# A change to a kernel

A Trainium2 kernel in raw Bass. Each change is traced through the code before it is run; then its result is given, and at the end why.

## The inputs

From the reference program:

~~~python
D_MODEL = 1024
BATCH = 1
SEQ = 256
DEPTH = 2
HEAD_DIM = 64
NSA_Q_HEADS = 6
NSA_KV_HEADS = 2
NSA_HPG = NSA_Q_HEADS // NSA_KV_HEADS
NSA_WIDTH = NSA_Q_HEADS * HEAD_DIM
N_BRANCH = 3
NSA_KV_COLS = N_BRANCH * 2 * NSA_KV_HEADS * HEAD_DIM
CMP_BLOCK = 32
CMP_STRIDE = 16
CMP_HIDDEN = 64
SEL_BLOCK = 64
SEL_TOP_N = 16
WINDOW = 512
FORCE_SCORE = 1.0e4
GLA_HEADS = 6
GLA_DK = 32
GLA_DV = 64
GLA_WIDTH = GLA_HEADS * GLA_DV
GLA_GATE_RANK = 16
GLA_GATE_NORM = 16.0
GLA_CHUNK = 64
POOL_WINDOWS = (2, 4, 8, 16)
POOL_GROUPS = 4
POOL_GROUP = 64
POOL_WIDTH = POOL_GROUPS * POOL_GROUP
MIX_WIDTH = NSA_WIDTH + GLA_WIDTH + POOL_WIDTH
SPLIT_SIZES = (NSA_WIDTH, NSA_KV_COLS, NSA_Q_HEADS * N_BRANCH,
               GLA_HEADS * GLA_DK, GLA_HEADS * GLA_DK, GLA_WIDTH, GLA_GATE_RANK, GLA_WIDTH,
               POOL_WIDTH)
P_IN = sum(SPLIT_SIZES)
D_FF = 4 * D_MODEL
ROPE_THETA = 500000.0
ROPE_DIM = HEAD_DIM // 4
Q_BLOCK = 128
SEL_Q_BLOCK = 32
LN_EPS = 1e-5
CONV_A = 4
def setup_inputs(seed=0):
    out = dict(first_inputs(seed))
    for name, value in second_inputs(seed + 1).items():
        if name != "x":
            out[name + "_2"] = value
    return out
def setup_inputs(seed=0):
    import zlib
    import numpy as np
    out = dict(_drawn_inputs(seed))
    spreads = {}
    factors = {'gla_b_gate': 8.0,
     'gla_norm_g': 8.0,
     'pool_scale': 8.0,
     'l0_lru_b_a_2': 39.829,
     'l0_lru_b_x_2': 8.0,
     'l0_ffn_conv_b_2': 5.399,
     'l1_ssm_conv_b_2': 7.753,
     'l1_ffn_conv_b_2': 8.0,
     'cmp_pos': 4.088}
    for name, (base, spread) in spreads.items():
        noise = np.random.default_rng([zlib.crc32(name.encode()), seed]).standard_normal(out[name].shape)
        drawn = base * np.exp(spread * noise) if base else spread * noise
        out[name] = __import__('jax').numpy.asarray(drawn.astype(out[name].dtype))
    for name, factor in factors.items():
        out[name] = (out[name] * factor).astype(out[name].dtype)
    return out
~~~

## The kernel

This version passes the check below. Parts that the changes do not touch are left out, as marked.

~~~python
from contextlib import ExitStack
import numpy as np
import concourse.bass as bass
from concourse import mybir
P = 128
F32 = mybir.dt.float32
F16 = mybir.dt.float16
ALU = mybir.AluOpType
ACT = mybir.ActivationFunctionType
AX_X = mybir.AxisListType.X
D = 1024
KT = D // P
S = 256
DEPTH = 2
META = 16
T = S + META
HD = 64
# ... lines 18 to 23 left out
FT2 = D_FF2 // P
SWA_J = 8
SWA_WINDOW = 128
SSM_TILES = 16
SSM_G = 8
# ... lines 29 to 34 left out
SLOT = 2048
MISC = 512
RAW = 4
SPLIT = 4
# ... lines 39 to 44 stand in the diff
    gk0, gv0 = gq0 + 192, gq0 + 384
    glr0 = gv0 + 384
# ... lines 47 to 50 left out
    run = lambda a, n: list(range(a, a + n))
    tiles = [kv(0, 0), kv(1, 0), kv(2, 0), q(0), q(1), q(2), kv(0, 1), kv(1, 1), kv(2, 1)]
# ... lines 53 to 60 left out
def griffin_tiles():
    run = lambda a, n: list(range(a, a + n))
    gate0, xr0, q0, k0, v0 = 0, D, 2 * D, 3 * D, 3 * D + 128
    tiles = [run(xr0 + 128 * i, 128) for i in range(8)]
# ... lines 65 to 67 left out
def mamba_tiles():
    run = lambda a, n: list(range(a, a + n))
    z0, x0, b0, c0, dt0 = 0, 2048, 4096, 5120, 6144
    tiles = [run(dt0, 32)]
# ... lines 72 to 78 stand in the diff
    out = []
    for i in range(FT2):
# ... lines 81 to 83 left out
    rows = [(g * NSA_J + j) * HD + i for j in range(NSA_J) for g in range(2) for i in range(HD)]
    return rows + list(range(384, 1024))
def griffin_mix_rows():
    rows = list(range(D))
    return rows + [D + (g * SWA_J + j) * HD + i for j in range(SWA_J) for g in range(2) for i in range(HD)]
def stream_items():
    items = []
    for l in range(DEPTH):
        items.append(("product", f"in1_{l}", KT, [len(t) for t in nsa_gla_pool_tiles()]))
# ... lines 93 to 98 left out
    items.append(("matrix", "lru", 2048))
    items.append(("product", "out_g", 16, [P] * KT))
# ... lines 101 to 112 stand in the diff
        slots.append(dict(name=name, at=at, width=width, first_k=first_k, ks=ks, tiles=tiles, release=None))
        at += width
        return len(slots) - 1
    for kind, name, *rest in stream_items():
        if kind == "matrix":
            matrices[name] = slot(name, rest[0])
            continue
        kt, widths = rest
        steps = []
        i = 0
        while i < len(widths):
            pair = [i]
            if i + 1 < len(widths):
                pair.append(i + 1)
            cols = sum(widths[j] for j in pair)
            for k0 in range(0, kt, 8):
                ks = min(8, kt - k0)
# ... lines 130 to 137 stand in the diff
    def add(self, name, width):
        self.at[name] = self.n
# ... lines 140 to 173 left out
PAR = parameter_columns()
CON = constant_columns()
SLOPES = [2.0 ** (-8.0 * (h + 1) / (2 * SWA_J)) for h in range(2 * SWA_J)]
def constants():
# ... lines 178 to 184 left out
    half = HD // 8
# ... lines 186 to 231 left out
    put("ssd_causal", np.where(r[None, :] >= r[:, None], 0.0, MASKED))
# ... lines 233 to 239 stand in the diff
        if prod and s["first_k"] + s["ks"] == prod["kt"]:
# ... lines 241 to 244 left out
    with ExitStack() as ctx:
        def sb(name, cols):
            return ctx.enter_context(nc.sbuf_tensor(name, [P, cols], F32))[:, :]
        def sem(name):
            return ctx.enter_context(nc.semaphore(name))
        raw = sb("raw", RAW * SLOT)
        high = ctx.enter_context(nc.sbuf_tensor("high", [P, SPLIT * SLOT], F16))[:, :]
        low = ctx.enter_context(nc.sbuf_tensor("low", [P, SPLIT * SLOT], F16))[:, :]
        misc = sb("misc", DEPTH * MISC)
        par = sb("par", PAR.n)
# ... lines 255 to 257 left out
        m_all = sb("m", KT * T).rearrange("p (k t) -> p k t", t=T)
        sq_all = sb("sq", KT * T).rearrange("p (k t) -> p k t", t=T)
# ... lines 260 to 263 left out
        arena = sb("arena", ARENA)
        psum = ctx.enter_context(nc.psum_tensor("psum", [P, 8, 512], F32))
        def bank(b, lo=0, hi=512, rows=slice(0, P)):
            return psum[rows, b, lo:hi]
        def shaped(ap, *dims):
            if len(dims) == 1:
                return ap
            names = "abc"[:len(dims)]
            return ap.rearrange(f"p ({' '.join(names)}) -> p {' '.join(names)}", **dict(zip(names, dims)))
# ... lines 273 to 280 left out
        def C(name, lo, hi, rows=slice(0, P)):
            return con[rows, CON[name] + lo:CON[name] + hi]
        def pcol(name, i, rows=slice(0, P)):
            return par[rows, PAR[name] + i:PAR[name] + i + 1]
        ident = C("ident", 0, P)
        h1 = h_all[:, :, META:T]
        eps_ln, eps_rms = C("eps", 0, 1), C("eps", 1, 2)
        def over(ap, n):
            return ap.unsqueeze(1).to_broadcast([ap.shape[0], n] + list(ap.shape[1:]))
        def along(ap, n):
            return ap.unsqueeze(len(ap.shape)).to_broadcast(list(ap.shape) + [n])
# ... lines 292 to 301 left out
        flat3 = lambda a: a.rearrange("p a b -> p (a b)")
# ... lines 303 to 315 left out
        (xr, gg, qt, kv_t, rg, ig, la, a_sc, th, gmix_a, v_swa) = carve(
            [(8, T), (8, T), (8, T), (3, T), (8, T), (8, T), (8, T), (8, T), (8, T), (8, T), (3, P)])
# ... lines 318 to 326 left out
        (xbc, z_t, b_tok, prev, seg, e2, cd, dtt, dts, y_rs, aneg) = carve(
# ... lines 328 to 333 stand in the diff
            if q < 2:
                return buf[rows, 0:3:2, :], shaped(bank(GLA_BANKS[q], rows=rows), 2, S)
            return buf[rows, 1, :], bank(GLA_BANKS[q], 0, S, rows)
        slot_full = [sem(f"slot_full{i}") for i in range(RAW)]
        high_ready, split_ready = sem("high_ready"), sem("split_ready")
        xh_ready, x_ready = sem("xh_ready"), sem("x_ready")
        fh_ready, params_scaled = sem("fh_ready"), sem("params_scaled")
        ya_high, y_split, xr_high, xr_split, tb_high, tb_split = sem("ya_high"), sem("y_split"), sem("xr_high"), sem("xr_split"), sem("tb_high"), sem("tb_split")
        ym_high, m_scaled, zy_normed = sem("ym_high"), sem("m_scaled"), sem("zy_normed")
        slot_free = sem("slot_free")
        tile_done = sem("tile_done")
        evacuated = [sem(f"evacuated{i}") for i in range(GB)]
# ... lines 346 to 348 left out
        sq_ready, sums_done, root_ready = sem("sq_ready"), sem("sums_done"), sem("root_ready")
# ... lines 350 to 354 left out
        cmp_scored, cmp_shifted, cmp_exped, cmp_ready, cmp_turned, ptc_ready = (
            sem("cmp_scored"), sem("cmp_shifted"), sem("cmp_exped"), sem("cmp_ready"), sem("cmp_turned"), sem("ptc_ready"))
        scores_done, scores_max, attn_exp, attn_p, p_turned, pt_ready, pv_done, mix_out = (
            sem("scores_done"), sem("scores_max"), sem("attn_exp"), sem("attn_p"), sem("p_turned"), sem("pt_ready"), sem("pv_done"), sem("mix_out"))
        gk_done, gk_biased, gk_logged, bcum_ready, decays_ready, gla_in, kend_ready = (
            sem("gk_done"), sem("gk_biased"), sem("gk_logged"), sem("bcum_ready"), sem("decays_ready"), sem("gla_in"), sem("kend_ready"))
        kend_turned, kend_tok_ready, a_done, a_masked, ds_done, s_ready, o_done, o_squared, o_sums, o_rstd, gla_mixed = (
            sem("kend_turned"), sem("kend_tok_ready"), sem("a_done"), sem("a_masked"), sem("ds_done"), sem("s_ready"),
            sem("o_done"), sem("o_squared"), sem("o_sums"), sem("o_rstd"), sem("gla_mixed"))
# ... lines 364 to 370 stand in the diff
        sw_scored, sw_max, sw_exp, sw_p, sw_turned, sw_pt, sw_pv, sw_out = (
            sem("sw_scored"), sem("sw_max"), sem("sw_exp"), sem("sw_p"), sem("sw_turned"), sem("sw_pt"), sem("sw_pv"), sem("sw_out"))
        dt_logged, cs_ready, dt_w, dtt_done, dtt_ready = (
            sem("dt_logged"), sem("cs_ready"), sem("dt_w"), sem("dtt_done"), sem("dtt_ready"))
        x_turned, xdt_ready, b_turned, b_ready = sem("x_turned"), sem("xdt_ready"), sem("b_turned"), sem("b_ready")
        cs_spread, seg_ready, ssd_exp, mt_ready, cd_ready, y_done, y_out, prev_ready, zy_ready, zy_sq, zy_sums, zy_rstd, y_ready = (
            sem("cs_spread"), sem("seg_ready"), sem("ssd_exp"), sem("mt_ready"), sem("cd_ready"), sem("y_done"), sem("y_out"),
            sem("prev_ready"), sem("zy_ready"), sem("zy_sq"), sem("zy_sums"), sem("zy_rstd"), sem("y_ready"))
        block = ctx.enter_context(nc.Block())
        class Tell:
            def __init__(self, eng, chain):
                self.eng, self.chain, self.counts, self.last = eng, chain, {}, None
            def __call__(self, ins, sem=None, value=None, n=1):
                sem = self.chain if sem is None else sem
                ins.then_inc(sem, n)
                self.counts[sem.name] = self.counts.get(sem.name, 0) + n
                self.last = (sem, self.counts[sem.name] if value is None else value)
# ... lines 388 to 394 stand in the diff
                eng.wait_ge(tile_done if kind == "tile" else slot_free, n)
        def ready_steps(name):
            prod = products[name]
# ... lines 398 to 400 left out
        def _(sp):
# ... lines 402 to 421 left out
        def _(pe):
            def await_slot(i):
                pe.wait_ge(split_ready, i + 1)
            def split_matmul(out, i, lo, hi, x, start, stop, rows=slice(0, P)):
                at = (i % SPLIT) * SLOT
                w_hi, w_lo = high[rows, at + lo:at + hi], low[rows, at + lo:at + hi]
# ... lines 428 to 453 stand in the diff
                    for step in steps[:ahead]:
                        for j in step[1]:
                            after(j)
                for step in steps[ahead:]:
# ... lines 458 to 470 stand in the diff
                            mm.then_inc(slot_free, 1)
                        if after and k == kt - 1:
                            after(j)
            def sum_squares(norm, k, n):
                pe.wait_ge(sq_ready, 8 * norm + k + 1)
# ... lines 476 to 478 left out
            def layer_norm(name, m):
                first = products[name]["first"]
                def mean(k):
# ... lines 482 to 723 left out
            def swa_values(b):
                c, g, half = SWA_BATCHES[b]
# ... lines 726 to 741 left out
                for k, (k0, kn) in enumerate(chunks):
# ... lines 743 to 753 stand in the diff
                        at = (3 * ci + v) * 32
                        mm = pe.transpose(bank(7, at, at + 32, slice(0, n)), dts[0:32, v, t0:t0 + n], C("ident", 0, 32, slice(0, 32)))
                mm.then_inc(dtt_done, 1)
                pe.wait_ge(conv_act, FT2 + 32)
                for ci, (t0, n) in enumerate(CHUNKS):
                    if ci == 0:
                        pe.wait_ge(dtt_ready, 1)
                    else:
                        pe.wait_ge(y_out, 8 * ci)
                    for i in range(4):
                        for t in range(4):
                            mm = pe.transpose(bank(4 + i, t * P, t * P + P, slice(0, n)), xbc[:, 4 * i + t, t0:t0 + n], ident)
# ... lines 766 to 780 stand in the diff
                        mm.then_inc(cs_spread, 1)
                    def outputs(g):
                        q = 8 * ci + g
# ... lines 784 to 791 stand in the diff
                            out = bank(4 + q % 2, (h // 2) * n, (h // 2) * n + n, o)
                            mm = pe.matmul(out, xdt[0:n, head * HD:head * HD + HD], seg[0:n, q % 2, h, 0:n], start=True, stop=(ci == 0))
                            if ci:
                                mm = pe.matmul(out, prev[:, head * HD:head * HD + HD], cd[:, q % 2, h, 0:n], start=False, stop=True)
                        if ci < 2:
                            mm = pe.matmul(bank(6 + q % 2, 0, 256), b_tok[0:n, g, :], xw[0:n, g * 256:g * 256 + 256], start=True, stop=True)
                        mm.then_inc(y_done, 1)
                    for g in range(9):
                        if g < 8:
# ... lines 801 to 806 stand in the diff
                        pe.wait_ge(zy_rstd, g - 3)
# ... lines 808 to 827 left out
        def _(act):
            tell = Tell(act, act_chain)
            def done(g):
# ... lines 831 to 846 stand in the diff
                        evac(t)
# ... lines 848 to 853 stand in the diff
                        wait(k)
# ... lines 855 to 988 left out
            def pre_norm(n, held=None):
# ... lines 990 to 998 left out
                high_x(sq_all, lambda k: act.wait_ge(u_ready, 8 * (n // 2) + k + 1))
            def out_product(name):
                first = products[name]["first"]
                def evac(t):
# ... lines 1003 to 1009 stand in the diff
                up = products[f"up2_{l}"]["first"]
                def gelu(i):
                    act.wait_ge(*evac_value(up + 2 * i))
                    tell(act.activation(cg[:, i % 2, :], cg[:, i % 2, :], ACT.Gelu_apprx_tanh), conv_act)
                def last_tap(t):
                    i, half = divmod(t, 2)
                    g, buf = up + t, (cg, cu)[half]
# ... lines 1017 to 1023 stand in the diff
                product(f"up2_{l}", last_tap)
                gelu(FT2 - 1)
                return out_product(f"down2_{l}")
            def griffin():
                first = products["in_g"]["first"]
                def evac(t):
# ... lines 1030 to 1041 stand in the diff
                product("in_g", evac)
                act.wait_ge(conv_done, 1)
# ... lines 1044 to 1050 left out
                for n in range(16):
                    act.wait_ge(lru_done, n + 1)
                    dst = (rg if n < 8 else ig)[:, n % 8, :]
# ... lines 1054 to 1104 left out
            def mamba():
# ... lines 1106 to 1115 left out
                def silu(i):
                    act.wait_ge(*evac_value(first + 1 + i))
                    tell(act.activation(xbc[:, i, :], xbc[:, i, :], ACT.Silu), conv_act)
                def evac(t):
                    if t == 0:
                        return softplus()
                    i, g = t - 1, first + t
# ... lines 1123 to 1136 stand in the diff
                for ci, (t0, n) in enumerate(CHUNKS):
# ... lines 1138 to 1145 stand in the diff
                            act.wait_ge(seg_ready, q + 1)
                            if q - 8 >= 2:
                                act.wait_ge(cd_ready, q - 8 - 1)
                                act.wait_ge(prev_ready, min(q - 1, 16))
                            act.activation(e2[:, q % 2], shaped(bank(2 + q % 2), 4, P), ACT.Exp)
# ... lines 1151 to 1156 stand in the diff
                    tell(act.activation(dst, xbc[:, 2 * g:2 * g + 2, :], ACT.Square), zy_sq)
                def high_y(g):
# ... lines 1159 to 1188 left out
            second_ffn(1)
            root_of_mean(11, T, eps_rms)
# ... lines 1191 to 1203 stand in the diff
                        evac(t)
# ... lines 1205 to 1210 stand in the diff
                    n = src.shape[2]
                    tell(dve.tensor_tensor(x_lo[:, k, 0:n], src[:, k, :], x_hi[:, k, 0:n], ALU.subtract), x_ready)
            def residual(name, n):
                first = products[name]["first"]
                def add(t):
# ... lines 1216 to 1223 stand in the diff
                tell(dve.reciprocal(rstd[:, 0:n], root[:, 0:n]))
                tell.settle()
            def layer_norm(m, which, l, held):
                dve.wait_ge(mean_done, m + 1)
                tell.settle()
                for k in range(0, KT, 2):
                    pair = m_all[:, k:k + 2, 0:S]
# ... lines 1231 to 1233 left out
                def low(k):
# ... lines 1235 to 1387 left out
            def post_norm(n, name):
                inverse_root(4 + n, T)
                for k in range(0, KT, 2):
# ... lines 1391 to 1393 left out
                    tell(dve.tensor_tensor(h_all[:, k:k + 2, :], h_all[:, k:k + 2, :], m_all[:, k:k + 2, :], ALU.add), h2_ready, n=2)
# ... lines 1395 to 1405 stand in the diff
                act0 = (0, FT2 + 32)[l]
# ... lines 1407 to 1409 left out
                def other_taps(t):
                    i, half = divmod(t, 2)
# ... lines 1412 to 1486 left out
            def swa_weigh(b):
                c, g, half = SWA_BATCHES[b]
                nk = SWA_KEYS[c]
                heads = 4 if c < 2 else 1
                st = sm[:, b % 2]
# ... lines 1492 to 1496 left out
                if c < 2:
                    s = s_at[b % 2][:, :, 0:nk]
                    tell(dve.tensor_tensor(s, s, along(st[:, 0, 0:heads], nk), ALU.mult), sw_p)
# ... lines 1500 to 1513 stand in the diff
                    tell(dve.tensor_scalar(dl, dt, aneg[r32, 0:1], -1.0, ALU.mult, ALU.mult))
# ... lines 1515 to 1520 left out
                def evac(t):
# ... lines 1522 to 1524 left out
                    if i == 16:
                        dve.wait_ge(ssd_end, 1)
                        tell(dve.tensor_tensor(w, dt, dl, ALU.mult), dt_w)
# ... lines 1528 to 1533 stand in the diff
                    for i in range(4):
                        dve.wait_ge(x_turned, 4 * ci + i + 1)
                        src = shaped(bank(4 + i, rows=rows), 8, HD)
                        ins = dve.tensor_tensor(shaped(xdt[rows, 512 * i:512 * i + 512], 8, HD), src, along(dtt[rows, ci, 0, 8 * i:8 * i + 8], HD), ALU.mult)
# ... lines 1538 to 1543 stand in the diff
                        if g >= 2:
                            dve.wait_ge(y_done, q - 1)
# ... lines 1546 to 1549 left out
                    def scores(g):
# ... lines 1551 to 1564 stand in the diff
                        for i in range(2):
                            t = xbc[:, 2 * g + i, t0:t0 + n]
# ... lines 1567 to 1580 stand in the diff
                def low_y(g):
# ... lines 1582 to 1618 left out
        def _(pool):
# ... lines 1620 to 1670 left out
            for ci, (t0, n) in enumerate(CHUNKS):
                if ci == 0:
                    continue
                for g in range(SSM_G):
                    q = 8 * ci + g
                    pool.wait_ge(ssd_exp, q + 1)
                    if g >= 2 or ci > 1:
# ... lines 1678 to 1683 stand in the diff
    out = np.zeros((a.shape[0], len(cols)), np.float32)
    at = [i for i, c in enumerate(cols) if c is not None]
# ... lines 1686 to 1689 left out
    return v.transpose(1, 0)
# ... lines 1691 to 1697 stand in the diff
            w = w[rows]
        prod = products[name]
        for i, pair, k0, ks in prod["steps"]:
            cols = [c for j in pair for c in tiles[j]]
            part = _columns_of(w[k0 * P:(k0 + ks) * P], cols).reshape(ks, P, len(cols)).transpose(1, 0, 2)
            stream[:, slots[i]["at"]:slots[i]["at"] + slots[i]["width"]] = part.reshape(P, -1)
    def put_matrix(name, parts):
        at = slots[matrices[name]]["at"]
# ... lines 1706 to 1712 left out
        for which in range(2):
# ... lines 1714 to 1722 left out
    put_product("in_g", x["l0_w_in_2"], griffin_tiles())
# ... lines 1724 to 1729 stand in the diff
        put_product(f"down2_{l}", x[f"l{l}_ffn_w_down_2"], straight_tiles(KT))
    return stream, np.concatenate(small, 1)
def lay_out_parameters(x):
    par = np.zeros((P, PAR.n), np.float32)
# ... lines 1734 to 1766 left out
def kernel(**inputs):
# ... lines 1768 to 1781 left out
    args = [nc.dram_tensor(n, a.shape, F32, kind="ExternalInput").ap() for n, a in arrays.items()]
    args.append(nc.dram_tensor("out_t", (P, KT, S), F32, kind="ExternalOutput").ap())
# ... lines 1784 to 1787 left out
~~~

## The check

Each version is built for the chip and then run in the instruction-level simulator with its race detector on. The run must end, and the outputs must be finite and agree with the reference within bounds. A version can fail by a data race, a semaphore race, a deadlock, NaN or inf, wrong values, a read of memory that it has not written, or a refusal by the build. The simulator fills memory that was never written with NaN and refuses most reads of bytes that still belong to an earlier tile.

## Change 1, to the kernel above

~~~diff
--- before.py
+++ after.py
@@ -39,6 +39,7 @@
 W_SCALE = 256.0
 GLA_BANKS = [4, 7, 2, 3]
 GB = 4
+BESIDE = {"in_z": (0, 1)}
 def nsa_gla_pool_tiles():
     q0, kv0, gate0 = 0, 384, 384 + 768
     gq0 = gate0 + 18
@@ -72,7 +73,9 @@
     tiles += [run(x0 + 128 * i, 128) for i in range(16)]
     tiles += [run(b0 + 128 * i, 128) for i in range(8)]
     tiles += [run(c0 + 128 * i, 128) for i in range(8)]
-    return tiles + [run(z0 + 128 * i, 128) for i in range(16)]
+    return tiles
+def gate_tiles():
+    return straight_tiles(SSM_TILES)
 def straight_tiles(n):
     return [list(range(P * i, P * i + P)) for i in range(n)]
 def ffn2_up_tiles():
@@ -101,12 +104,14 @@
     items.append(("product", "up2_0", KT, [P] * (2 * FT2)))
     items.append(("product", "down2_0", FT2, [P] * KT))
     items.append(("product", "in_m", KT, [len(t) for t in mamba_tiles()]))
+    items.append(("product", "in_z", KT, [P] * SSM_TILES))
     items.append(("product", "out_m", SSM_TILES, [P] * KT))
     items.append(("product", "up2_1", KT, [P] * (2 * FT2)))
     items.append(("product", "down2_1", FT2, [P] * KT))
     return items
 def plan_stream():
     slots, products, matrices = [], {}, {}
+    banks, nth, previous = [], [], []
     at, tile = 0, 0
     def slot(name, width, first_k=0, ks=0, tiles=()):
         nonlocal at
@@ -130,8 +135,15 @@
                 steps.append((slot(name, ks * cols, k0, ks, tuple(pair)), pair, k0, ks))
             i += len(pair)
         products[name] = dict(first=tile, kt=kt, widths=widths, steps=steps)
+        for j in range(len(widths)):
+            beside = BESIDE.get(name, range(GB))
+            bank = beside[j % len(beside)]
+            before = [t for t, b in enumerate(banks) if b == bank]
+            banks.append(bank)
+            nth.append(len(before) + 1)
+            previous.append(before[-1] if before else None)
         tile += len(widths)
-    return slots, products, matrices, at
+    return slots, products, matrices, at, (banks, nth, previous)
 class Columns:
     def __init__(self):
         self.n, self.at = 0, {}
@@ -233,7 +245,7 @@
     put("eps", np.tile([LN_EPS, RMS_EPS], (P, 1)))
     return c
 def two_stacks(nc, stream, small, params, consts, x_t, meta_t, out_t):
-    slots, products, matrices, stream_width = plan_stream()
+    slots, products, matrices, stream_width, (BANK, NTH, PREVIOUS) = plan_stream()
     freed = 0
     for s in slots:
         prod = products.get(s["name"])
@@ -328,6 +340,9 @@
             [(32, T), (SSM_TILES, T), (SSM_G, P), (2048,), (2, 4, P), (2, 4, P), (2, 4, P), (3, 3, 32), (6, T), (2, T), (2,)])
         ym_hi, ym_lo = halves(flat3(z_t), SSM_TILES, T)
         xdt = m_flat[:, 0:2048]
+        groups = lambda buf: shaped(buf.rearrange("p a b c -> p (a b c)")[:, 0:SSM_G * 4 * META], SSM_G, 4, META)
+        seg_all = groups(seg)
+        cs_diag = flat3(y_rs)[0:32, 0:SSM_G * 4 * META]
         xw = sq_all.rearrange("p k t -> p (k t)")[:, 0:2048]
         def gla_out(buf, q):
             rows = slice(64 * (q % 2), 64 * (q % 2) + 64)
@@ -364,7 +379,8 @@
         pool_in, pooled, pool_done, pool_mixed = sem("pool_in"), sem("pooled"), sem("pool_done"), sem("pool_mixed")
         relu_ready, f_ready = sem("relu_ready"), sem("f_ready")
         conv_acc, conv_done, conv_act = sem("conv_acc"), sem("conv_done"), sem("conv_act")
-        lru_softplus, ssd_end = sem("lru_softplus"), sem("ssd_end")
+        lru_softplus, ssd_end, gates_act = sem("lru_softplus"), sem("ssd_end"), sem("gates_act")
+        diag_ready = sem("diag_ready")
         lru_done, lru_gated, lru_log, lru_exp, lru_root, lru_a2, lru_out = (
             sem("lru_done"), sem("lru_gated"), sem("lru_log"), sem("lru_exp"), sem("lru_root"), sem("lru_a2"), sem("lru_out"))
         v2_turned, v2_ready = sem("v2_turned"), sem("v2_ready")
@@ -388,7 +404,7 @@
             def settle(self):
                 self.eng.wait_ge(*self.last)
         def evac_value(g):
-            return evacuated[g % GB], g // GB + 1
+            return evacuated[BANK[g]], NTH[g]
         def freed_by_pe(eng, i):
             if i >= 0:
                 kind, n = slots[i]["release"]
@@ -428,26 +444,35 @@
                 pe.matmul(out, w_hi, x[0], start=start, stop=False)
                 pe.matmul(out, w_hi, x[1], start=False, stop=False)
                 return pe.matmul(out, w_lo, x[0], start=False, stop=stop)
+            def bank_free(g):
+                if PREVIOUS[g] is not None:
+                    pe.wait_ge(*evac_value(PREVIOUS[g]))
+            def tile(name, step, k, j, rhs, n):
+                prod = products[name]
+                slot, pair, k0, _ = step
+                widths, g, w = prod["widths"], prod["first"] + j, prod["widths"][j]
+                at = (k - k0) * sum(widths[t] for t in pair) + sum(widths[t] for t in pair if t < j)
+                return split_matmul(bank(BANK[g], 0, n, slice(0, w)), slot, at, at + w, rhs(k), start=(k == 0), stop=(k == prod["kt"] - 1))
+            def single_tile(name, j, rhs, n):
+                step = products[name]["steps"][j // 2]
+                await_slot(step[0])
+                bank_free(products[name]["first"] + j)
+                for k in range(KT):
+                    mm = tile(name, step, k, j, rhs, n)
+                mm.then_inc(tile_done, 1)
             def product(name, rhs, ready, n, after=None):
                 prod = products[name]
-                first, kt, widths, steps = prod["first"], prod["kt"], prod["widths"], prod["steps"]
-                def columns(step, k, j):
-                    _, pair, k0, _ = step
-                    return (k - k0) * sum(widths[t] for t in pair) + sum(widths[t] for t in pair if t < j)
-                def tile(step, k, j):
-                    g, w, at = first + j, widths[j], columns(step, k, j)
-                    return split_matmul(bank(g % GB, 0, n, slice(0, w)), step[0], at, at + w, rhs(k), start=(k == 0), stop=(k == kt - 1))
+                first, kt, steps = prod["first"], prod["kt"], prod["steps"]
                 ahead = 2 if steps[0][3] == steps[1][3] == kt else 0
                 for step in steps[:ahead]:
                     await_slot(step[0])
                     for j in step[1]:
-                        if first + j >= GB:
-                            pe.wait_ge(*evac_value(first + j - GB))
+                        bank_free(first + j)
                 for k in range(kt if ahead else 0):
                     ready(k)
                     for step in steps[:ahead]:
                         for j in step[1]:
-                            mm = tile(step, k, j)
+                            mm = tile(name, step, k, j, rhs, n)
                             if k == kt - 1:
                                 mm.then_inc(tile_done, 1)
                 if ahead and after:
@@ -458,13 +483,12 @@
                     i, pair, k0, ks = step
                     await_slot(i)
                     for j in pair:
-                        g = first + j
-                        if k0 == 0 and g >= GB:
-                            pe.wait_ge(*evac_value(g - GB))
+                        if k0 == 0:
+                            bank_free(first + j)
                         for k in range(k0, k0 + ks):
                             if j == 0:
                                 ready(k)
-                            mm = tile(step, k, j)
+                            mm = tile(name, step, k, j, rhs, n)
                         if k == kt - 1:
                             mm.then_inc(tile_done, 1)
                         elif j == pair[-1]:
@@ -743,11 +767,28 @@
                     mm = pe.matmul(bank(0, 0, heads * P, slice(g * HD, g * HD + HD)), v_swa[0:kn, k, g * HD:g * HD + HD],
                                    pt_sw[0:kn, k, 0:heads * P], start=(k == 0), stop=(k == len(chunks) - 1))
                 mm.then_inc(sw_pv, 1)
+            def first_chunk():
+                n = META
+                for g in range(SSM_G):
+                    pe.matmul(bank(3, g * n, g * n + n, slice(0, n)), xbc[:, 16 + g, 0:n], xbc[:, 24 + g, 0:n], start=True, stop=True)
+                pe.wait_ge(diag_ready, 1)
+                pe.matmul(bank(2), C("mean", 0, P, slice(0, 32)), cs_diag, start=True, stop=True).then_inc(cs_spread, SSM_G)
+                pe.wait_ge(mt_ready, SSM_G)
+                for head in range(4 * SSM_G):
+                    g, h = divmod(head, 4)
+                    pe.matmul(bank(4, head // 2 * n, head // 2 * n + n, slice(64 * (h % 2), 64 * (h % 2) + 64)),
+                              xdt[0:n, head * HD:head * HD + HD], seg_all[0:n, g, h, :], start=True, stop=True)
+                for g in range(SSM_G):
+                    mm = pe.matmul(bank((5, 6, 7, 2)[g // 2], 256 * (g % 2), 256 * (g % 2) + 256), b_tok[0:n, g, :],
+                                   xw[0:n, g * 256:g * 256 + 256], start=True, stop=True)
+                mm.then_inc(y_done, SSM_G)
             def mamba():
                 product("in_m", x_at, operand_ready(8), T)
                 first = products["in_m"]["first"]
                 for t in range(GB):
-                    pe.wait_ge(*evac_value(first + 48 - t))
+                    pe.wait_ge(*evac_value(first + 32 - t))
+                for j in range(2):
+                    single_tile("in_z", j, x_at, T)
                 pe.wait_ge(dt_w, 1)
                 for ci, (t0, n) in enumerate(CHUNKS):
                     for v in range(3):
@@ -766,15 +807,21 @@
                         mm.then_inc(x_turned, 1)
                     if ci < 2:
                         for g in range(SSM_G):
-                            mm = pe.transpose(bank(g // 4, (g % 4) * P, (g % 4) * P + P, slice(0, n)), xbc[:, 16 + g, t0:t0 + n], ident)
+                            mm = pe.transpose(bank(2 + g // 4, (g % 4) * P, (g % 4) * P + P, slice(0, n)), xbc[:, 16 + g, t0:t0 + n], ident)
                         mm.then_inc(b_turned, 1)
                         pe.wait_ge(b_ready, ci + 1)
+                    else:
+                        for j in (8, 9):
+                            single_tile("in_z", j, x_at, T)
                     pe.wait_ge(xdt_ready, ci + 1)
+                    if ci == 0:
+                        first_chunk()
+                        continue
                     def spread(g):
                         q = 8 * ci + g
                         if g >= 2:
-                            pe.wait_ge(mt_ready, q - 1)
-                        pe.matmul(bank(q % 2, 0, n, slice(0, n)), xbc[:, 16 + g, t0:t0 + n], xbc[:, 24 + g, t0:t0 + n], start=True, stop=True)
+                            pe.wait_ge(y_out, q - 1)
+                        pe.matmul(bank(4 + q % 2, 256, 256 + n, slice(0, n)), xbc[:, 16 + g, t0:t0 + n], xbc[:, 24 + g, t0:t0 + n], start=True, stop=True)
                         for h in range(4):
                             mm = pe.matmul(bank(2 + q % 2, h * n, h * n + n), C("ident", 4 * g + h, 4 * g + h + 1, slice(0, 32)).to_broadcast([32, P]),
                                            dts[0:32, 1, t0:t0 + n], start=True, stop=True)
@@ -784,8 +831,6 @@
                         pe.wait_ge(mt_ready, q + 1)
                         if ci:
                             pe.wait_ge(cd_ready, q - 8 + 1)
-                        if g >= 2:
-                            pe.wait_ge(y_out, q - 1)
                         for h in range(4):
                             o = slice(64 * (h % 2), 64 * (h % 2) + 64)
                             head = 4 * g + h
@@ -801,6 +846,8 @@
                             spread(g)
                         if g:
                             outputs(g - 1)
+                        if g in GATE_GROUPS:
+                            single_tile("in_z", 8 * (ci - 1) + 1 + g, x_at, T)
                 for g in range(SSM_G):
                     pe.wait_ge(zy_sq, g + 1)
                     if g >= 4:
@@ -831,16 +878,19 @@
                 act.wait_ge(tile_done, g + 1)
             def evacuate(dst, g, n, func=ACT.Copy, rows=slice(0, P), scale=1.0):
                 done(g)
-                tell(act.activation(dst, bank(g % GB, 0, n, rows), func, scale=scale / W_SCALE), evacuated[g % GB], g // GB + 1)
-            def high_part(i):
+                tell(act.activation(dst, bank(BANK[g], 0, n, rows), func, scale=scale / W_SCALE), *evac_value(g))
+            def high_part(i, half=None):
                 if i >= len(slots):
                     return
-                w, at = slots[i]["width"], (i % SPLIT) * SLOT
+                w, at, off = slots[i]["width"], (i % SPLIT) * SLOT, (i % RAW) * SLOT
+                if half is not None:
+                    w //= 2
+                    at, off = at + half * w, off + half * w
                 freed_by_pe(act, i - SPLIT)
                 if i >= SPLIT:
                     act.wait_ge(split_ready, i - SPLIT + 1)
                 act.wait_ge(slot_full[i % RAW], 16 * (i // RAW + 1))
-                tell(act.activation(high[:, at:at + w], raw[:, (i % RAW) * SLOT:(i % RAW) * SLOT + w], ACT.Copy, scale=W_SCALE), high_ready)
+                tell(act.activation(high[:, at:at + w], raw[:, off:off + w], ACT.Copy, scale=W_SCALE), high_ready if half != 0 else None)
             def product(name, evac, hold=False):
                 for i, tiles in ready_steps(name):
                     for t in tiles:
@@ -848,6 +898,10 @@
                     if not (hold and i == products[name]["steps"][-1][0]):
                         high_part(i + SPLIT)
                 return i + SPLIT
+            def single_tile(name, j, dst, n):
+                evacuate(dst, products[name]["first"] + j, n)
+                if j:
+                    high_part(products[name]["steps"][(j - 1) // 2][0] + SPLIT, (j - 1) % 2)
             def high_x(src, wait=None):
                 for k in range(KT):
                     if wait:
@@ -1003,7 +1057,7 @@
                     g = first + t
                     warm_root(t)
                     done(g)
-                    tell(act.activation(sq_all[:, t, :], bank(g % GB, 0, T), ACT.Square, scale=1.0 / W_SCALE), sq_ready)
+                    tell(act.activation(sq_all[:, t, :], bank(BANK[g], 0, T), ACT.Square, scale=1.0 / W_SCALE), sq_ready)
                     evacuate(m_all[:, t, :], g, T)
                 return product(name, evac, hold=True)
             def second_ffn(l):
@@ -1017,7 +1071,7 @@
                     done(g)
                     if i >= 2:
                         act.wait_ge(f_ready, 2 * FT1 + FT2 * l + i - 1)
-                    tell(act.activation(buf[:, i % 2, :], bank(g % GB, 0, T), ACT.Identity, scale=pcol(f"ffn_w{l}", 2 * 2 * FT2 + t),
+                    tell(act.activation(buf[:, i % 2, :], bank(BANK[g], 0, T), ACT.Identity, scale=pcol(f"ffn_w{l}", 2 * 2 * FT2 + t),
                                         bias=pcol(f"ffn_b{l}", t)), conv_acc)
                     if half and i:
                         gelu(i - 1)
@@ -1030,12 +1084,12 @@
                     i, g = t % 8, first + t
                     if t < 8:
                         done(g)
-                        tell(act.activation(xr[:, i, :], bank(g % GB, 0, T), ACT.Identity, scale=pcol("lru_w", 24 + i), bias=pcol("lru_b", i)), conv_acc)
+                        tell(act.activation(xr[:, i, :], bank(BANK[g], 0, T), ACT.Identity, scale=pcol("lru_w", 24 + i), bias=pcol("lru_b", i)), conv_acc)
                     elif t < 16:
                         evacuate(gg[:, i, :], g, T, ACT.Gelu_apprx_tanh)
                     elif t < 24:
                         done(g)
-                        act.activation(kv_t[:, 2, META * i:META * i + META], bank(g % GB, 2 * P, T), ACT.Copy, scale=float(HD) ** -0.5 / W_SCALE)
+                        act.activation(kv_t[:, 2, META * i:META * i + META], bank(BANK[g], 2 * P, T), ACT.Copy, scale=float(HD) ** -0.5 / W_SCALE)
                         evacuate(qt[:, i, :], g, T, scale=float(HD) ** -0.5)
                     else:
                         evacuate(kv_t[:, i, :], g, T)
@@ -1123,14 +1177,14 @@
                     if i == 8:
                         act.wait_ge(cs_ready, 1)
                         tell(act.activation(dts[0:32, 4, :], dts[0:32, 4, :], ACT.Exp, scale=-1.0), ssd_end)
-                    if i < 32:
-                        done(g)
-                        tell(act.activation(xbc[:, i, :], bank(g % GB, 0, T), ACT.Identity, scale=pcol("ssm_w", 96 + i), bias=pcol("ssm_b", i)), conv_acc)
-                    else:
-                        evacuate(z_t[:, i - 32, :], g, T, ACT.Silu)
-                    if 1 <= i <= 32:
+                    done(g)
+                    tell(act.activation(xbc[:, i, :], bank(BANK[g], 0, T), ACT.Identity, scale=pcol("ssm_w", 96 + i), bias=pcol("ssm_b", i)), conv_acc)
+                    if i:
                         silu(i - 1)
                 product("in_m", evac)
+                silu(31)
+                for j in range(2):
+                    single_tile("in_z", j, z_t[:, j, :], T)
                 act.wait_ge(dtt_done, 1)
                 act.activation(dtt[0:META, 0], shaped(bank(7, 0, 96, slice(0, META)), 3, 32), ACT.Copy)
                 tell(act.activation(dtt[:, 1:3], shaped(bank(7, 96, 288), 2, 3, 32), ACT.Copy), dtt_ready)
@@ -1138,8 +1192,15 @@
                     if ci < 2:
                         act.wait_ge(b_turned, ci + 1)
                         for i in range(2):
-                            ins = act.activation(b_tok[0:n, 4 * i:4 * i + 4, :], shaped(bank(i, rows=slice(0, n)), 4, P), ACT.Copy)
+                            ins = act.activation(b_tok[0:n, 4 * i:4 * i + 4, :], shaped(bank(2 + i, rows=slice(0, n)), 4, P), ACT.Copy)
                         tell(ins, b_ready)
+                    else:
+                        for j in (8, 9):
+                            single_tile("in_z", j, z_t[:, j, :], T)
+                    if ci == 0:
+                        act.wait_ge(seg_ready, SSM_G)
+                        tell(act.activation(seg_all[0:n], seg_all[0:n], ACT.Exp), ssd_exp, n=SSM_G)
+                        continue
                     for g in range(SSM_G):
                         q = 8 * ci + g
                         if ci:
@@ -1151,6 +1212,13 @@
                         act.wait_ge(seg_ready, q + 1)
                         s = seg[0:n, q % 2, :, 0:n]
                         tell(act.activation(s, s, ACT.Exp), ssd_exp)
+                        if g in GATE_GROUPS:
+                            j = 8 * (ci - 1) + 1 + g
+                            single_tile("in_z", j, z_t[:, j, :], T)
+                high_part(products["in_z"]["steps"][-1][0] + SPLIT, 1)
+                tell.settle()
+                for g in range(0, SSM_TILES, 4):
+                    tell(act.activation(z_t[:, g:g + 4, :], z_t[:, g:g + 4, :], ACT.Silu), gates_act)
                 for g in range(SSM_G):
                     act.wait_ge(zy_ready, g + 1)
                     dst = (u_all if g < 4 else m_all)[:, 2 * (g % 4):2 * (g % 4) + 2, :]
@@ -1191,13 +1259,16 @@
         @block.vector
         def _(dve):
             tell = Tell(dve, dve_chain)
-            def low_part(i):
+            def low_part(i, half=None):
                 if i >= len(slots):
                     return
-                w, at = slots[i]["width"], (i % SPLIT) * SLOT
+                w, at, off = slots[i]["width"], (i % SPLIT) * SLOT, (i % RAW) * SLOT
+                if half is not None:
+                    w //= 2
+                    at, off = at + half * w, off + half * w
                 dve.wait_ge(high_ready, i + 1)
-                tell(dve.scalar_tensor_tensor(low[:, at:at + w], raw[:, (i % RAW) * SLOT:(i % RAW) * SLOT + w], W_SCALE,
-                                              high[:, at:at + w], ALU.mult, ALU.subtract), split_ready)
+                tell(dve.scalar_tensor_tensor(low[:, at:at + w], raw[:, off:off + w], W_SCALE, high[:, at:at + w], ALU.mult,
+                                              ALU.subtract), split_ready if half != 0 else None)
             def product(name, evac=lambda t: None, hold=False):
                 for i, tiles in ready_steps(name):
                     for t in tiles:
@@ -1205,6 +1276,9 @@
                     if not (hold and i == products[name]["steps"][-1][0]):
                         low_part(i + SPLIT)
                 return i + SPLIT
+            def behind_tile(name, j):
+                if j > 0:
+                    low_part(products[name]["steps"][(j - 1) // 2][0] + SPLIT, (j - 1) % 2)
             def low_x(src, p):
                 for k in range(KT):
                     dve.wait_ge(xh_ready, 8 * p + k + 1)
@@ -1216,8 +1290,8 @@
                     g = first + t
                     dve.wait_ge(tile_done, g + 1)
                     dve.wait_ge(m_scaled, n + 1)
-                    tell(dve.scalar_tensor_tensor(m_all[:, t, 0:S], bank(g % GB, 0, S), 1.0 / W_SCALE, m_all[:, t, 0:S], ALU.mult, ALU.add),
-                         evacuated[g % GB], g // GB + 1)
+                    tell(dve.scalar_tensor_tensor(m_all[:, t, 0:S], bank(BANK[g], 0, S), 1.0 / W_SCALE, m_all[:, t, 0:S], ALU.mult, ALU.add),
+                         *evac_value(g))
                 return product(name, add, hold=True)
             def inverse_root(norm, n):
                 dve.wait_ge(root_ready, norm + 1)
@@ -1395,11 +1469,11 @@
             def taps(dst, g, count, acc_value, weight):
                 dve.wait_ge(conv_acc, acc_value)
                 for back in range(1, count):
-                    ins = dve.scalar_tensor_tensor(dst[:, back:T], bank(g % GB, 0, T - back), weight(count - 1 - back), dst[:, back:T], ALU.mult, ALU.add)
+                    ins = dve.scalar_tensor_tensor(dst[:, back:T], bank(BANK[g], 0, T - back), weight(count - 1 - back), dst[:, back:T], ALU.mult, ALU.add)
                     if back < count - 1:
                         tell(ins)
                         tell.settle()
-                tell(ins, evacuated[g % GB], g // GB + 1)
+                tell(ins, *evac_value(g))
             def second_ffn(l):
                 up = products[f"up2_{l}"]["first"]
                 acc0 = (8, 8 + 2 * FT2 + 32)[l]
@@ -1500,14 +1574,34 @@
                 else:
                     s = s_at[b % 2].rearrange("p a b -> p (a b)")[:, 0:nk]
                     tell(dve.tensor_scalar(s, s, st[:, 0, 0:1], None, ALU.mult), sw_p)
+            def first_chunk():
+                n = META
+                rows = slice(0, n)
+                seg_heads = seg_all[rows].rearrange("p a b c -> p (a b) c")
+                dve.wait_ge(cs_spread, SSM_G)
+                tell(dve.tensor_tensor(seg_heads, shaped(bank(2, rows=rows), 32, n), along(dtt[rows, 0, 1, :], n), ALU.subtract))
+                tell.settle()
+                tell(dve.tensor_tensor(seg_heads, seg_heads, over(C("ssd_causal", 0, n, rows), 32), ALU.min), seg_ready, n=SSM_G)
+                dve.wait_ge(ssd_exp, SSM_G)
+                tell(dve.tensor_tensor(seg_all[rows], seg_all[rows],
+                                       shaped(bank(3, 0, SSM_G * n, rows), SSM_G, n).unsqueeze(2).to_broadcast([n, SSM_G, 4, n]), ALU.mult),
+                     mt_ready, n=SSM_G)
+                dve.wait_ge(y_done, SSM_G)
+                for i in range(4):
+                    ins = dve.tensor_copy(prev[:, 512 * i:512 * i + 512], bank((5, 6, 7, 2)[i]))
+                tell(ins, prev_ready, n=SSM_G)
+                x = xbc[:, 0:16, 0:n]
+                tell(dve.tensor_tensor(x, x, along(par[:, PAR["d_skip"]:PAR["d_skip"] + 16], n), ALU.mult))
+                tell.settle()
+                tell(dve.tensor_tensor(x, x, shaped(bank(4, 0, 16 * n), 16, n), ALU.add), y_out, n=SSM_G)
             def mamba():
                 first = products["in_m"]["first"]
                 r32 = slice(0, 32)
                 dt, cs, w, ab, dl = (dts[r32, i, :] for i in range(5))
                 def step_sizes():
                     dve.wait_ge(tile_done, first + 1)
-                    tell(dve.tensor_scalar(dt, bank(first % GB, 0, T, r32), 1.0 / W_SCALE, pcol("dt_bias", 0, r32), ALU.mult, ALU.add),
-                         evacuated[first % GB], first // GB + 1)
+                    tell(dve.tensor_scalar(dt, bank(BANK[first], 0, T, r32), 1.0 / W_SCALE, pcol("dt_bias", 0, r32), ALU.mult, ALU.add),
+                         *evac_value(first))
                     dve.wait_ge(dt_logged, 1)
                     tell(dve.scalar_tensor_tensor(dt, dt, 0.0, ab, ALU.max, ALU.add))
                     tell.settle()
@@ -1528,6 +1622,8 @@
                     if i < 32:
                         taps(xbc[:, i, :], first + t, 4, 8 + 2 * FT2 + t, lambda tap: pcol("ssm_w", tap * 32 + i))
                 product("in_m", evac)
+                tell(dve.scalar_tensor_tensor(shaped(cs_diag, 32, META), along(C("ident", 0, 32, r32), META), float(D),
+                                              over(cs[:, 0:META], 32), ALU.mult, ALU.mult), diag_ready)
                 dve.wait_ge(dtt_ready, 1)
                 for ci, (t0, n) in enumerate(CHUNKS):
                     rows = slice(0, n)
@@ -1538,6 +1634,9 @@
                         if ci < 2:
                             ins = dve.tensor_tensor(shaped(xw[rows, 512 * i:512 * i + 512], 8, HD), src, along(dtt[rows, ci, 2, 8 * i:8 * i + 8], HD), ALU.mult)
                     tell(ins, xdt_ready)
+                    if ci == 0:
+                        first_chunk()
+                        continue
                     def segments(g):
                         q = 8 * ci + g
                         dve.wait_ge(cs_spread, q + 1)
@@ -1551,14 +1650,12 @@
                         q = 8 * ci + g
                         dve.wait_ge(ssd_exp, q + 1)
                         s = seg[rows, q % 2, :, 0:n]
-                        tell(dve.tensor_tensor(s, s, over(bank(q % 2, 0, n, rows), 4), ALU.mult), mt_ready)
+                        tell(dve.tensor_tensor(s, s, over(bank(4 + q % 2, 256, 256 + n, rows), 4), ALU.mult), mt_ready)
                     def outputs(g):
                         q = 8 * ci + g
                         dve.wait_ge(y_done, q + 1)
                         st = prev[:, 256 * g:256 * g + 256]
-                        if ci == 0:
-                            tell(dve.tensor_copy(st, bank(6 + q % 2, 0, 256)), prev_ready)
-                        elif ci == 1:
+                        if ci == 1:
                             tell(dve.tensor_tensor(shaped(st, 4, HD), shaped(st, 4, HD), e2[:, q % 2, :, P - 1:P].to_broadcast([P, 4, HD]), ALU.mult))
                             tell.settle()
                             tell(dve.tensor_tensor(st, st, bank(6 + q % 2, 0, 256), ALU.add), prev_ready)
@@ -1567,14 +1664,19 @@
                             ins = dve.scalar_tensor_tensor(t, t, pcol("d_skip", 2 * g + i), bank(4 + q % 2, i * n, i * n + n), ALU.mult, ALU.add)
                         tell(ins, y_out)
                     for g in range(10):
+                        if g >= 2:
+                            outputs(g - 2)
                         if 1 <= g < 9:
                             scores(g - 1)
+                        if 1 <= g < 9:
+                            behind_tile("in_z", 8 * (ci - 1) + g - 2)
                         if g < 8:
                             segments(g)
-                        if g >= 2:
-                            outputs(g - 2)
-                tell.settle()
+                behind_tile("in_z", 15)
+                behind_tile("in_z", 16)
+                dve.wait_ge(y_out, 3 * SSM_G)
                 for g in range(SSM_G):
+                    dve.wait_ge(gates_act, g // 2 + 1)
                     t = xbc[:, 2 * g:2 * g + 2, :]
                     tell(dve.tensor_tensor(t, t, z_t[:, 2 * g:2 * g + 2, :], ALU.mult), zy_ready)
                 tell.settle()
@@ -1678,6 +1780,7 @@
                         pool.wait_ge(y_done, q - 1)
                     tell(pool.tensor_tensor(cd[:, q % 2], e2[:, q % 2], over(xbc[:, 24 + g, t0:t0 + n], 4), ALU.mult), cd_ready)
             hidden_low(2 * FT1 + FT2, FT2, cg, cu, 2, f2_hi, f2_lo, f_prod)
+GATE_GROUPS = range(1, 7)
 SWA_KEYS = [P, 2 * P, T]
 SWA_BATCHES = [(c, g, half) for c in range(2) for g in range(2) for half in range(2)] + [(2, 0, 0), (2, 1, 0)]
 def _columns_of(a, cols):
@@ -1691,7 +1794,7 @@
 def _twice(a):
     return np.concatenate([a, a], 0)
 def lay_out_stream(x):
-    slots, products, matrices, width = plan_stream()
+    slots, products, matrices, width, _ = plan_stream()
     stream = np.zeros((P, width), np.float32)
     def put_product(name, w, tiles, rows=None):
         if rows is not None:
@@ -1724,6 +1827,7 @@
     put_matrix("lru", [x["l0_lru_w_a_2"].transpose(1, 0, 2), x["l0_lru_w_x_2"].transpose(1, 0, 2)])
     put_product("out_g", x["l0_w_out_2"], straight_tiles(KT), griffin_mix_rows())
     put_product("in_m", x["l1_w_in_2"], mamba_tiles())
+    put_product("in_z", x["l1_w_in_2"], gate_tiles())
     put_product("out_m", x["l1_w_out_2"], straight_tiles(KT))
     for l in range(2):
         put_product(f"up2_{l}", x[f"l{l}_ffn_w_up_2"], ffn2_up_tiles())
~~~

### Trace

1. Hunks in order, without judgement.
- `BESIDE`, `mamba_tiles`, `gate_tiles`, `stream_items`: `in_m` keeps 33 tiles and the 16 gate tiles become `in_z`.
- `plan_stream`: BANK, NTH and PREVIOUS replace `g % GB` and `g // GB + 1`; `in_z` uses banks 0 and 1.
- Buffers and semaphores: `seg_all` over `seg`, `cs_diag` over `y_rs`, new `gates_act` and `diag_ready`.
- PE: `bank_free`, `single_tile`, `first_chunk`; B transposes move to banks 2-3, the C·B scores to bank 4 + q%2 at column 256; the `y_out` wait moves into `spread`.
- ACT: half-slot `high_part`, gate tiles copied and Silu done afterwards.
- DVE: half-slot `low_part`, `behind_tile`, `first_chunk`, and `outputs` first in the loop.
- Layout: `in_z` packed from `l1_w_in_2`.

2. Columns and slots. Before: 49 tiles, 25 steps. After: 33 tiles give 17 steps (the last holds one tile) and 16 give 8, again 25. `gate_tiles` covers columns 0..2047, which is `z0 = 0`. Each `in_z` slot is 8·256 = 2048 wide. `out_m` slots are also 8·256. Halving gives 1024, so no half is uneven.

3. Bank counters. Does a product that starts off a multiple of four break the wait? `banks` is global over all tiles, `nth` counts on that bank, and `previous` is the last tile there. `bank_free` waits for exactly that count. For `in_m`, tiles 32, 31, 30, 29 have banks 0, 3, 2, 1, so the `first + 32 - t` loop covers all four. `in_z` 0 follows `in_m` 32 on bank 0; `in_z` 1 follows 29 on bank 1. `out_m` 0 and 1 follow `in_z` 14 and 15. Increments on one bank stay ordered, since a tile is issued only after its predecessor's evacuation. The printed `% GB` uses are all replaced; the evacuations in left-out lines cannot be seen.

4. Which gate tiles run? PE does j=0,1 before the chunks; chunk 1, g=1..6 gives `8*(ci-1)+1+g` = 2..7; chunk 2 starts with 8,9 and g=1..6 gives 10..15. ACT uses the same indices in the same order. All 16 appear once.

5. Half slots on ACT. The product loop ends by splitting `in_z` step 3. j=1 splits half 0 of step 4, j=2 half 1, up to j=15 for half 0 of `out_m` slot 3, then the final `high_part(..., 1)`. At j=1 `evacuate` has waited for tile 1, so step 0 is free. Only half 1 increments `high_ready`; half 0 goes to the chain. The count remains one per slot.

6. Half slots on DVE. `behind_tile` gets -1,0,1..6 in chunk 1, 7..14 in chunk 2, then 15,16. That is j=1..16 once each. Half 0 also waits `high_ready, i + 1`, which needs ACT's next tile. Does this close a cycle?
- DVE g=3, j=1 needs ACT tile 2 at g=1. PE issues it after `outputs(0)`, which needs scores 0 from DVE g=1. This is met.
- DVE g=5 needs tile 4 (g=3), whose PE place needs scores 2, made at DVE g=3, and `y_out` of group 1, also g=3. Met.
- Chunk 2, DVE g=1, j=7 needs ACT tile 8, which precedes ACT's group loop. PE issues tile 8 before its `xdt_ready` wait and needs step 4's low part, done at chunk 1, g=4. Met.
- PE tile 14 (chunk 2, g=5) needs step 7, split by DVE j=8 at chunk 2, g=2. Met.
- The last, j=15 and 16, need ACT's closing `high_part`, whose release is tile 15. The last DVE work that ACT needs before it, `segments(7)`, stands ahead of them in DVE's order. Met.

7. Group loop. PE `spread(g)` waits `y_out, q - 1`, so output g-2. DVE makes it first in iteration g; it needs `y_done` of g-2, from PE iteration g-1, which needs scores g-2 from DVE iteration g-1. ACT g waits `prev_ready` of g-2, also first in DVE g. No cycle. With the old order kept, `segments(g)` would have waited on `spread(g)`, which waits on output g-2, so the move of `outputs` is needed and present.

8. Bank sharing, 4 + q%2. Scores use columns 256..383, outputs 0..255. PE writes outputs only after `mt_ready, q + 1`, when DVE has read the scores. PE writes the next scores in that bank after `y_out`, when DVE has read the outputs. Banks 2/3 and 6/7 are also released: output g-2 follows `cd_ready`, which follows ACT's e2 read. The Trainium skill's PSUM page says `first_mm` clears bits over the bank, not data; each y accumulation is an adjacent start/stop pair, so no open sum is hit.

9. First chunk, PE. Scores: 8·16 = 128 columns of bank 3. Spread: 32·16 = 512 columns, exactly bank 2. `cs_diag` holds ident·1024·cs, 512 of the 544 columns of `y_rs`; times a mean matrix of 1/D this yields cs of each head on all rows. The fill of "mean" is left out, but its name and D agree. Banks 2/3 held B transposes; `b_ready` closes ACT's read. Outputs land at `head // 2 * 16`, half by head parity, 256 columns of bank 4, matching `2*g + h//2`. States fill banks 5, 6, 7, 2; bank 2 was read before `mt_ready`.

10. First chunk, DVE and ACT. `seg_all` is 512 of 1024 columns, rows 0..15, all written before Exp. The multiply has three free dimensions, with one PSUM input; the skill lists three 3-D patterns for `tensor_tensor` beside the partition count, so it fits. The add on `xbc` also has one PSUM input. Is the state layout right? `prev[:, 512*i]` from banks 5,6,7,2 carries groups 2i and 2i+1. Counters: `cs_spread`, `seg_ready`, `ssd_exp`, `mt_ready`, `y_done`, `prev_ready`, `y_out` each reach 8, so q=8 continues correctly. `cd_ready` still counts from chunk 1.

11. Reuse across chunks. PE waits `y_out, 8` before new transposes; all DVE copies precede it. The `xbc` scaling in place touches columns 0..15 after `x_turned`. `seg` is rewritten only after `x_turned` of chunk 1, behind PE's reads. `cs` was finished before `cs_ready`, which precedes `ssd_end`, for which DVE waits at i=16.

12. Late reads of `x_at`. Most gate matmuls now run after `xdt` (`m_flat`) and `xw` (`sq_all`) are first written. Do x_hi/x_lo share them? Their allocation is left out; `low_x` subtracts x_hi from a separate `src`, and no printed line places them in m, sq or the arena. This stays the one unseen point.

13. Tail. ACT settles on its last `high_ready`, behind every z copy in its FIFO. Silu takes four groups of four tiles; DVE waits `gates_act, g // 2 + 1`, covering tiles 2g, 2g+1. `y_out` reaches 24 = 3·8, replacing the removed settle. `conv_act` still totals FT2+32, so the later FFN offsets hold.

14. Nothing printed fails. The riskiest new access is the score in bank 4 + q%2 beside the outputs, closed by `pe.wait_ge(y_out, q - 1)` and `pe.wait_ge(mt_ready, q + 1)`. The forecast is a pass, with the unseen home of x as the residue.

Verdict before the run: it passes the check (chance of passing: 84 in 100).

### Result

The version passed the check.

## Why change 1 passed

A near version failed with a data race:

~~~text
RaceCondition: Single-core race (core 0)
READ(arena) without proper synchronization with prior op WRITE(arena) which is DVE instruction #1213, but this READ is only synchronized with DVE instructions through #1210.
Prior Instruction I-18898 : DVE TensorScalarPtr out=[dt.float32@arena_set+4224:[[21900, 128], [1, 128]]] in=[dt.float32@arena_set+4224:[[21900, 128], [1, 128]], dt.float32@par_set+881:[[898, 128], [1, 1]], dt.float32@psum_set+2688:[[4096, 128], [1, 128]]] op0=AluOpType.mult reverse0=False op1=AluOpType.add reverse1=False apply_transpose=False is_tensor_scalar_addr=False is_scalar_tensor_tensor=True is_tensor_tensor_scan=False negate_second_output=False  update:S[y_out]++1
[cut]
~~~

From that version to this one:

~~~diff
--- before.py
+++ after.py
@@ -1675,4 +1675,5 @@
                 behind_tile("in_z", 15)
                 behind_tile("in_z", 16)
+                dve.wait_ge(y_out, 3 * SSM_G)
                 for g in range(SSM_G):
                     dve.wait_ge(gates_act, g // 2 + 1)
~~~

The easiest break is the start of the final `ALU.mult` of `xbc` by `z_t`. The change drops the `tell.settle()` there. If kept, it would now have waited on `behind_tile`'s last `split_ready`. That comes from a later instruction of the same in-order engine, so it should cover the outputs as well; this was not run. `dve.wait_ge(y_out, 3 * SSM_G)` makes the multiplies wait for every output. The count is exact: 8 from `first_chunk`, 8 from each later chunk, 24 in all.

The near version lacks only that line. Its message names the unordered write: PSUM 2688 is 5·512 + 128, so bank 5, `i` = 1. Arena 4224 is 15·272 + 144 if `xbc` starts the arena, so tile 15, chunk 2, `outputs(7)`, the last `y_out` increment. The reader is cut off; likely it is the group 7 multiply, which reads tiles 14 and 15. Synchronisation through #1210 fits `scores(7)`, learned through PE's `y_done`; this is also inference.

The rule, from the message and the DVE skill page, is that queue order is not enough for a same-engine read after write on DVE; a wait that covers the write, or an explicit drain, has to stand between. That page also measured the hazard gone with one intervening DVE op. Here two low parts and seven multiplies probably lie between, so harm on a chip is doubtful and not run.

The other risk, `segments(g)` waiting on a `spread(g)` that waits on `y_out`, is closed by `outputs(g - 2)` standing first.

The trace in hindsight. The forecast was right. Step 13 decided the point the near run exposes: `y_out` reaches 24 = 3·8 and takes the place of the removed settle. It did not say which write and read that wait orders, and step 14 named the bank 4 + q%2 scores as the riskiest access instead. Recounting upholds the slots (17 + 8 = 25), the half-slot indices 1 to 16, the gate tiles 0 to 15 and the deadlock check in steps 6 and 7. Step 12 rested on left-out lines, the home of `x_at`; the pass settles in the simulator that no flagged overlap exists there. Step 9 took the fill of "mean" from its name; the right values support it.

To carry over. When a `tell.settle()` that guards a read is removed, check that an explicit drain or a wait that covers the producer stands before that engine reads the data: a wait on the producer's own semaphore at a count that includes it, on one told by a later compute instruction of the same engine, or on one that another engine told after such a wait.
